# A change to a kernel

A Trainium2 kernel in raw Bass. Each change is traced through the code before it is run; then its result is given, and at the end why.

## The inputs

From the reference program:

~~~python
D_MODEL = 1024
BATCH = 1
SEQ = 256
DEPTH = 1
DEC_BATCH = 8
DEC_SEQ = 4
PAST_LEN = 2048
PAGE_SIZE = 128
H_A = 4
DK_A = 128
DV_A = 128
D_A = H_A * DK_A
DV_TOT_A = H_A * DV_A
HGRN_CHUNK = 64
H_B = 8
HD_B = 64
D_B = H_B * HD_B
LORA_W = 64
LORA_A = 64
LORA_G = 128
RW_START = 2 * D_A + 2 * DV_TOT_A
RW_COLS = 3 * D_B + LORA_W + LORA_A + LORA_G
GATE_START = RW_START + RW_COLS
D_IN = GATE_START + 2 * D_MODEL
N_EXPERTS = 32
TOP_K = 4
D_FF = 1024
SWIGLU_LIMIT = 7.0
SWIGLU_ALPHA = 1.702
MOE_BLOCK = 128
EPS = 1e-6
RWKV_GN_EPS = 64e-5
kernel_name = "hgrn2_rwkv7_gated_moe_decode_step"
_drawn_inputs = setup_inputs
def setup_inputs(seed: int = 0) -> dict:
    key = jax.random.key(seed)
    ks = jax.random.split(key, 32)
    def nrm(k, shape, scale):
        return jax.random.normal(k, shape, jnp.float32) * scale
    return {
        "x_prompt": nrm(ks[0], (BATCH, SEQ, D_MODEL), 1.0),
        "x_sample": nrm(ks[1], (DEC_BATCH, DEC_SEQ, D_MODEL), 1.0),
        "state_hgrn": nrm(ks[2], (DEPTH, DEC_BATCH, H_A, DK_A, DV_A), 0.5),
        "state_rwkv": nrm(ks[3], (DEPTH, DEC_BATCH, H_B, HD_B, HD_B), 0.3),
        "state_shift": nrm(ks[4], (DEPTH, DEC_BATCH, D_MODEL), 1.0),
        "norm1_w": 1.0 + nrm(ks[5], (DEPTH, D_MODEL), 0.02),
        "w_in": nrm(ks[6], (DEPTH, D_MODEL, D_IN), D_MODEL ** -0.5),
        "hgrn_lb_logits": nrm(ks[7], (DEPTH + 1, D_A), 0.5),
        "hgrn_gnorm_w": 1.0 + nrm(ks[8], (DEPTH, DV_A), 0.02),
        "rwkv_mu": jax.random.uniform(ks[9], (DEPTH, RW_COLS), jnp.float32),
        "rwkv_w0": nrm(ks[10], (DEPTH, D_B), 0.5),
        "rwkv_w2": nrm(ks[11], (DEPTH, LORA_W, D_B), 0.5 * LORA_W ** -0.5),
        "rwkv_a0": nrm(ks[12], (DEPTH, D_B), 0.1),
        "rwkv_a2": nrm(ks[13], (DEPTH, LORA_A, D_B), 0.5 * LORA_A ** -0.5),
        "rwkv_g2": nrm(ks[14], (DEPTH, LORA_G, D_B), LORA_G ** -0.5),
        "rwkv_k_k": 0.85 + nrm(ks[15], (DEPTH, D_B), 0.02),
        "rwkv_k_a": 1.0 + nrm(ks[16], (DEPTH, D_B), 0.02),
        "rwkv_r_k": nrm(ks[17], (DEPTH, H_B, HD_B), 0.1),
        "rwkv_ln_w": 1.0 + nrm(ks[18], (DEPTH, D_B), 0.02),
        "rwkv_ln_b": nrm(ks[19], (DEPTH, D_B), 0.02),
        "w_branch_a": nrm(ks[20], (DEPTH, DV_TOT_A, D_MODEL), DV_TOT_A ** -0.5),
        "w_branch_b": nrm(ks[21], (DEPTH, D_B, D_MODEL), D_B ** -0.5),
        "w_out": nrm(ks[22], (DEPTH, D_MODEL, D_MODEL), D_MODEL ** -0.5),
        "norm2_w": 1.0 + nrm(ks[23], (DEPTH, D_MODEL), 0.02),
        "router_w": nrm(ks[24], (DEPTH, D_MODEL, N_EXPERTS), D_MODEL ** -0.5),
        "router_b": nrm(ks[25], (DEPTH, N_EXPERTS), 0.01),
        "expert_w_gu": nrm(ks[26], (DEPTH, N_EXPERTS, D_MODEL, 2 * D_FF), D_MODEL ** -0.5),
        "expert_b_gu": nrm(ks[27], (DEPTH, N_EXPERTS, 2 * D_FF), 0.01),
        "expert_w_down": nrm(ks[28], (DEPTH, N_EXPERTS, D_FF, D_MODEL), D_FF ** -0.5),
        "expert_b_down": nrm(ks[29], (DEPTH, N_EXPERTS, D_MODEL), 0.01),
        "final_norm_w": 1.0 + nrm(ks[30], (D_MODEL,), 0.02),
    }
def setup_inputs(seed=0):
    import zlib
    import numpy as np
    out = dict(_drawn_inputs(seed))
    spreads = {}
    factors = {'rwkv_k_k': 3.53, 'expert_b_gu': 8.0, 'expert_b_down': 8.0, 'final_norm_w': 2.764}
    for name, (base, spread) in spreads.items():
        noise = np.random.default_rng([zlib.crc32(name.encode()), seed]).standard_normal(out[name].shape)
        drawn = base * np.exp(spread * noise) if base else spread * noise
        out[name] = __import__('jax').numpy.asarray(drawn.astype(out[name].dtype))
    for name, factor in factors.items():
        out[name] = (out[name] * factor).astype(out[name].dtype)
    return out
~~~

## The kernel

This version passes the check below. Parts that the changes do not touch are left out, as marked.

~~~python
from contextlib import ExitStack
import concourse.bass as bass
from concourse import mybir
P = 128
F32 = mybir.dt.float32
I32 = mybir.dt.int32
BF16 = mybir.dt.bfloat16
U32 = mybir.dt.uint32
ALU = mybir.AluOpType
ACT = mybir.ActivationFunctionType
AX = mybir.AxisListType
D = 1024
KT = D // P
NP_, NS = 256, 32
NB, TS = 8, 4
NT = NP_ + NS
NX = NT + NB
TILES = [(0, 128), (128, 128), (256, 32)]
HA, DA = 4, 128
HB, DB = 8, 64
DR = HB * DB
C = 32
NC_P = NP_ // C
FM = 4 * NT
NE, TOPK = 32, 4
DFF = 1024
EPS = 1e-6
GN_EPS = 64e-5
LIMIT, ALPHA = 7.0, 1.702
W_SCALE = -0.6065306597126334
SLOTS = 64
OVER = (NT * TOPK) // (SLOTS + 1)
BLOCKS = NE + OVER
TABS = BLOCKS + 2
TW = 7
RING, CH = 12, 2048
RING_MIX = 4
CPC = 256
N_IN = 23
MIX_CHUNKS = N_IN + 4 + 4
ECH = 12
def bcast(ap, shape):
    return ap.to_broadcast(shape)
def layer_kernel(nc, x_prompt, x_sample, state_hgrn, state_rwkv, state_shift, norm1_w, w_in, hgrn_lb_logits,
# ... lines 45 to 49 left out
    with ctx:
        def sb(name, cols, dt=F32, rows=P):
            return ctx.enter_context(nc.sbuf_tensor(name, [rows, cols], dt))
        def sem(name):
            return ctx.enter_context(nc.semaphore(name))
# ... lines 55 to 57 left out
        def take(n):
            a = arena[:, at[0]:at[0] + n]
            at[0] += n
            return a
# ... lines 62 to 66 left out
        before = take(128)
# ... lines 68 to 91 left out
        xnT = take(KT * NX)
        fm = [take(FM) for _ in range(12)]
        tm = take(4 * 3 * 512)
        hiT, hgT, vT, gT = (tm[:, i * 1536:(i + 1) * 1536] for i in range(4))
        scratch = ring[:, RING_MIX * CH:]
        PL, HR, ZR = scratch[:, 0:5952], scratch[:, 5952:11072], scratch[:, 11072:16384]
# ... lines 98 to 122 left out
        bank = [ctx.enter_context(nc.psum_tensor(f"bank{i}", [P, 512], F32)) for i in range(8)]
        late = sb("late", 136)
        lt = [0]
        def ltake(n):
            a = late[:, lt[0]:lt[0] + n]
            lt[0] += n
            return a
# ... lines 130 to 150 left out
        def rtake(n):
            a = arena[:, rt[0]:rt[0] + n]
            rt[0] += n
            return a
# ... lines 155 to 162 left out
        bt = ctx.enter_context(nc.sbuf_tensor("block_table", [1, 64], I32))
        nblk = ctx.enter_context(nc.sbuf_tensor("block_count", [1, 2], I32))
        i8 = ctx.enter_context(nc.sbuf_tensor("expert_index", [P, 24], U32))
        braw = arena[:, off_lora:off_lora + 2 * DFF]
        bdn = arena[0:NE, off_lnw:off_lnw + D]
        bgu3 = fm[6][:, 0:DFF].bitcast(BF16)
# ... lines 169 to 175 left out
        smp_dram = nc.dram_tensor("smp_dram", [HB, NB, TS, 6, DB], F32, kind="Internal").ap()
        ysm_dram = nc.dram_tensor("ysm_dram", [2, HB, NB, TS, 32], F32, kind="Internal").ap()
        names = {}
        def S(name):
            if name not in names:
                names[name] = sem(name)
            return names[name]
        counts = {}
        def done(ins, name):
            ins.then_inc(S(name), 1)
            counts[name] = counts.get(name, 0) + 1
            return counts[name]
        def done_wait(eng, ins, name):
            eng.wait_ge(S(name), done(ins, name))
        ring_loaded = [sem(f"ring_loaded{i}") for i in range(RING_MIX)]
        w_loaded = [sem(f"w_loaded{c}") for c in range(KT)] + ring_loaded
        w_used = sem("w_used")
        v_in = w_in[0].rearrange("(k p) c -> p k c", p=P)
        HGRN0, RW0, GATE0 = 0, 2048, 3840
        starts = [RW0 + CPC * i for i in range(7)] + [CPC * i for i in range(8)] + [GATE0 + CPC * i for i in range(8)]
        ba, bb, wo = (w.rearrange("(k p) c -> p k c", p=P) for w in (w_branch_a[0], w_branch_b[0], w_out[0]))
        def mix_chunk(n):
            s = n % RING_MIX if n < N_IN + 6 else n - (N_IN + 6) + RING_MIX
            slot = ring[:, s * CH:(s + 1) * CH]
            if n < N_IN:
                return slot.rearrange("p (k c) -> p k c", k=KT), v_in[:, :, starts[n]:starts[n] + CPC]
            n -= N_IN
            src, k0 = [(ba, 0), (ba, 2), (bb, 0), (bb, 2), (wo, 0), (wo, 2), (wo, 4), (wo, 6)][n]
            return slot.rearrange("p (k c) -> p k c", k=2), src[:, k0:k0 + 2, :]
        v_gu = expert_w_gu[0].rearrange("e (k p) c -> e p k c", p=P)
        v_dn = expert_w_down[0].rearrange("e (k p) c -> e p k c", p=P)
        def w_slot(c):
            s = c + RING_MIX if c < KT else c - KT
            return ring[:, s * CH:(s + 1) * CH]
        def w_load(eng, e, c):
            if c < KT:
                eng.dma_start(w_slot(c), v_gu[bass.ds(e, 1), :, c, :].rearrange("e p c -> (e p) c")).then_inc(w_loaded[c], 16)
            else:
                k = 2 * (c - KT)
                eng.dma_start(w_slot(c).rearrange("p (k c) -> p k c", k=2),
                              v_dn[bass.ds(e, 1), :, k:k + 2, :].rearrange("e p k c -> (e p) k c")).then_inc(w_loaded[c], 16)
        def w_wait(c, i):
            mixer = int(c < 2) if c < KT else len(range(c - KT, MIX_CHUNKS - 2, RING_MIX))
            return i * 16 + 16 * (mixer + 1)
        def acc(t, half):
            return bank[2 + 2 * t + half][:, :] if t < 2 else bank[7][NS * half:NS * half + NS, :]
        block = ctx.enter_context(nc.Block())
        def pj_after(n):
            return 2 * (n + 1) if n < 11 else 27 if n < 13 else 32 if n < 15 else 32 + 2 * (n - 14)
        E_BLOCK = 32
        @block.sync
        def _(sp):
            for t, (o, n) in enumerate(TILES):
                src = x_prompt[0, o:o + n, :] if t < 2 else x_sample.rearrange("b t d -> (b t) d")
                sp.dma_start(xs[0:n, t, :], src).then_inc(S(f"x_loaded{t}"), 16)
            sp.dma_start(xn[NS:NS + NB, 2, :], state_shift[0]).then_inc(S("shift_loaded"), 16)
            sp.dma_start(norm_bc, norm1_w.partition_broadcast(P)).then_inc(S("norm_loaded"), 16)
            for n in list(range(N_IN + 4)) + [N_IN + 6, N_IN + 7, N_IN + 4, N_IN + 5]:
                if n == N_IN + 6:
                    sp.wait_ge(S("oa_done"), 3)
                    for t, (o, rows) in enumerate(TILES):
                        src = x_prompt[0, o:o + rows, :] if t < 2 else x_sample.rearrange("b t d -> (b t) d")
                        sp.dma_start(xr[0:rows, t, :], src).then_inc(S("xr_loaded"), 16)
                    sp.dma_start(norm_bc, norm2_w.partition_broadcast(P)).then_inc(S("norm_loaded"), 16)
                    sp.wait_ge(S("rws_out"), 32)
                if n >= RING_MIX and n < N_IN + 6:
                    m = n - RING_MIX
                    if m < N_IN:
                        sp.wait_ge(S("pj_done"), pj_after(m))
# ... lines 245 to 248 left out
                dst, src = mix_chunk(n)
                sp.dma_start(dst, src).then_inc(ring_loaded[n % RING_MIX] if n < N_IN + 6 else w_loaded[n - N_IN - 6], 16)
            sp.wait_ge(S("ob_var"), 3)
            for x in (0, 2, 3):
                sp.dma_start(braw[NE * x:NE * x + NE, :], expert_b_gu[0]).then_inc(S("braw_loaded"), 16)
            sp.wait_ge(S("merged"), 8)
            sp.dma_start(bdn, expert_b_down[0]).then_inc(S("bdn_loaded"), 16)
            sp.wait_ge(S("rwp_out"), 16)
            sp.wait_ge(S("ysm_st"), 32)
            for c in range(2, KT):
                w_load(sp, 0, c)
            sp.wait_ge(S("wo_done"), 3)
            for c in [0, 1] + list(range(KT, ECH)):
                w_load(sp, 0, c)
            sp.wait_ge(S("xn_done"), 6)
            sp.dma_start(norm_bc, final_norm_w.partition_broadcast(P)).then_inc(S("norm_loaded"), 16)
            sp.wait_ge(S("blocks"), 1)
            with sp.Fori(0, sp.value_load(nblk[0:1, 1:2], min_val=NE - 1, max_val=TABS - 2)) as i:
                e = sp.value_load(bt[0:1, bass.ds(i + 1, 1)], min_val=0, max_val=NE - 1)
                for c in range(ECH):
                    sp.wait_ge(w_used, i * ECH + (c + 1))
                    w_load(sp, e, c)
            for t, (o, rows) in enumerate(TILES):
                sp.wait_ge(S("xn_done"), 6 + t + 1)
                dst = y_prompt[0, o:o + rows, :] if t < 2 else y_sample.rearrange("b t d -> (b t) d")
                sp.dma_start(dst, xr[0:rows, t, :]).then_inc(S("y_out"), 16)
            sp.wait_ge(S("shift_out"), 32)
# ... lines 276 to 278 left out
            sp.wait_ge(S("y_out"), 48)
        @block.tensor
        def _(pe):
            mm = nc.tensor.matmul
            def chunk_ready(n):
                if n < N_IN + 6:
                    pe.wait_ge(ring_loaded[n % RING_MIX], 16 * (n // RING_MIX + 1))
                else:
                    pe.wait_ge(w_loaded[n - N_IN - 6], 16)
            pe.wait_ge(S("ident"), 1)
            for t, (o, n) in enumerate(TILES):
                pe.wait_ge(S("xn_done"), t + 1)
                if t == 2:
                    pe.wait_ge(S("shift_loaded"), 16)
                rows = n if t < 2 else NS + NB
                for k in range(KT):
                    b = bank[2 * t + k // 4] if t < 2 else bank[4]
                    c = (k % 4) * 128 if t < 2 else k * 40
                    i = nc.tensor.transpose(b[:, c:c + rows], xn[0:rows, t, k * P:(k + 1) * P], ident[0:rows, 0:rows])
                    if k % 4 == 3 and (t < 2 or k == 7):
                        done(i, "xT_done")
            xv = xnT.rearrange("p (k t) -> p k t", k=KT)
            def project(k, n, j, cols):
                slot, _ = mix_chunk(n)
                b = bank[k % 4] if k < E_BLOCK else bank[k % 2]
                for kt in range(KT):
                    i = mm(b[:, 0:cols], slot[:, kt, j * P:(j + 1) * P], xv[:, kt, 0:cols], start=(kt == 0), stop=(kt == KT - 1))
                done(i, "pj_done")
            def bank_free(k):
                if k >= E_BLOCK:
                    pe.wait_ge(S("pj_evac"), max(E_BLOCK, k - 1))
                elif k >= 4:
                    pe.wait_ge(S("pj_evac"), k - 3)
# ... lines 312 to 383 left out
            def f4(a, h, o, n):
                return a[:, h * NT + o:h * NT + o + n]
# ... lines 386 to 454 left out
            AR = arena[:, off3 + 5 * FM:off3 + 7 * FM].rearrange("p (a t) -> p a t", a=2)
# ... lines 456 to 459 left out
            def gate_tile():
                k = gate_k[0]
                if k >= E_BLOCK + 16:
                    return
                gate_k[0] += 1
                n = 15 + (k - E_BLOCK) // 2
                if k % 2 == 0:
                    chunk_ready(n)
                bank_free(k)
                project(k, n, k % 2, NT)
            for u in range(4):
# ... lines 471 to 543 left out
                for c in range(4):
                    r = slice(C * c, C * c + C)
                    for hh in range(4):
                        h, s, hp = 4 * G + hh, 64 * (hh % 2), hh // 2
                        W, TA = wta[r, hh * P:hh * P + 64], wta[r, hh * P + 64:(hh + 1) * P]
# ... lines 549 to 583 left out
            def gated_T(t, src, b):
                rows = TILES[t][1]
                for q in range(4):
                    i = nc.tensor.transpose(b[:, q * P:q * P + rows], src[0:rows, t * 512 + q * P:t * 512 + (q + 1) * P],
                                            ident[0:rows, 0:rows])
                done(i, "gated_T")
# ... lines 590 to 593 left out
            for br in range(2):
# ... lines 595 to 601 left out
                for j in range(KT):
# ... lines 603 to 609 left out
                    done(i, "branch")
            pe.wait_ge(S("xr_loaded"), 48)
            pe.wait_ge(S("rwp_end"), 1)
            for t, (o, rows) in enumerate(TILES):
# ... lines 614 to 629 left out
            def x2_T(t):
                rows = TILES[t][1]
                pe.wait_ge(S("xn_done"), 3 + t + 1)
                if t == 1:
                    pe.wait_ge(S("x2T_evac"), 2)
                for k in range(KT):
                    b, c = (bank[k // 4], (k % 4) * P) if t < 2 else (bank[6], k * NS)
                    i = nc.tensor.transpose(b[:, c:c + rows], x2[0:rows, t, k * P:(k + 1) * P], ident[0:rows, 0:rows])
                    if k % 4 == 3 and (t < 2 or k == 7):
                        done(i, "x2T")
            def logits(t):
                o, rows = TILES[t]
                for kt in range(KT):
                    i = mm(bank[0][0:rows, t * NE:(t + 1) * NE], x2T[:, kt * NT + o:kt * NT + o + rows],
                           rw_sb[:, kt * NE:(kt + 1) * NE], start=(kt == 0), stop=(kt == KT - 1))
                return i
# ... lines 646 to 667 left out
            def pick():
                for t, (o, rows) in enumerate(TILES):
                    for h in range(2):
                        i = mm(bank[6][64 * h:64 * h + 64, :], sel[0:rows, t * SLOTS:(t + 1) * SLOTS],
                               x2[0:rows, t, h * 512:(h + 1) * 512], start=(t == 0), stop=(t == 2), skip_group_check=True)
                i.then_inc(S("picked"), 1)
            def pick_T():
                for q in range(4):
                    i = nc.tensor.transpose(bank[6][:, q * P:(q + 1) * P], xg[:, q * P:(q + 1) * P], ident)
                i.then_inc(S("picked_T"), 1)
            def lhs_cols(a, kt):
                c = (kt % 4) * P + SLOTS * (kt // 4)
                return a[:, c:c + SLOTS]
            def b_down(t):
                o, rows = TILES[t]
                for h in range(2):
                    mm(acc(t, h), wT[:, o:o + rows], bdn[:, h * 512:(h + 1) * 512], start=False, stop=True, skip_group_check=True)
            def add(t):
                o, rows = TILES[t]
                for h in range(2):
                    i = mm(acc(t, h), GT[:, o:o + rows], yo[:, h * 512:(h + 1) * 512], start=False, stop=True,
                           skip_group_check=True)
                return i
            pe.wait_ge(S("weights_ready"), 1)
            for t, (o, rows) in enumerate(TILES):
                i = nc.tensor.transpose(bank[0][0:NE, o:o + rows], wte[0:rows, t * NE:(t + 1) * NE], ident[0:rows, 0:rows])
            done(i, "wT")
            pe.wait_ge(S("sel_ready"), 1)
            pick()
            pe.wait_ge(S("bdn_loaded"), 16)
            pe.wait_ge(S("wT_evac"), 1)
            b_down(0)
            pe.wait_ge(S("xg_evac"), 1)
            pick_T()
            b_down(1)
            b_down(2)
            pe.wait_ge(S("bgu3"), 1)
            pe.wait_ge(S("blocks"), 1)
            pairs = pe.value_load(nblk[0:1, 0:1], min_val=NE // 2, max_val=TABS // 2)
            with pe.Fori(0, pairs) as i:
                for x in range(2):
                    pe.wait_ge(S("rows_evac"), i * 2 + x + 1)
                    if x == 1:
                        for t, (o, rows) in enumerate(TILES):
                            ins = nc.tensor.transpose(bank[6][:, o:o + rows], gsel[0:rows, t * P:(t + 1) * P], ident[0:rows, 0:rows])
                        ins.then_inc(S("gt_T"), 1)
                    for c in range(KT):
                        pe.wait_ge(w_loaded[c], i * 32 + (w_wait(c, 0) + 16 * x))
                        if c == 6:
                            if x == 0:
                                pe.wait_ge(S("gsel_ready"), i + 1)
                            for q in (0, 2, 1, 3):
                                mm(bank[q % 2][64 * (q // 2):64 * (q // 2) + 64, :], ind[:, x * SLOTS:(x + 1) * SLOTS],
                                   bgu3[:, q * 512:(q + 1) * 512], start=False, stop=False, skip_group_check=True)
                        for q in (0, 2, 1, 3):
                            if c == 0 and q == 1:
                                pe.wait_ge(S("y_evac"), i * 4 + 2 * x + 2)
                            ins = mm(bank[q % 2][64 * (q // 2):64 * (q // 2) + 64, :], lhs_cols(xT, c),
                                     w_slot(c)[:, q * 512:(q + 1) * 512], start=(c == 0), stop=(c == KT - 1), skip_group_check=True)
                        ins.then_inc(w_used, 1)
                    pe.wait_ge(S("sel_ready"), i * 2 + x + 2)
                    pe.wait_ge(S("gt_evac"), i + 1 + x)
                    pick()
                    if x == 0:
                        for t in range(3):
                            ins = add(t)
                        ins.then_inc(S("added"), 1)
                        pe.wait_ge(S("xg_evac"), i * 2 + 2)
                        pick_T()
                    pe.wait_ge(S("act_ready"), i * 2 + x + 1)
                    for q in range(4):
                        ins = nc.tensor.transpose(bank[0][:, q * P:(q + 1) * P], act_s[:, q * P:(q + 1) * P], ident)
                    ins.then_inc(S("actT"), 1)
                    if x == 1:
                        pe.wait_ge(S("xg_evac"), i * 2 + 3)
                        pick_T()
                    pe.wait_ge(S("actT_evac"), i * 2 + x + 1)
                    for c in range(KT, ECH):
                        pe.wait_ge(w_loaded[c], i * 32 + (w_wait(c, 0) + 16 * x))
                        for kk in range(2):
                            kt = 2 * (c - KT) + kk
                            for h in range(2):
                                ins = mm(bank[1][64 * h:64 * h + 64, :], lhs_cols(actT, kt), w_slot(c)[:, kk * D + h * 512:kk * D + (h + 1) * 512],
                                         start=(kt == 0), stop=(kt == KT - 1), skip_group_check=True)
                        ins.then_inc(w_used, 1)
            pe.wait_ge(S("y_evac"), pairs * 4 + 2)
            for t in range(3):
                done(add(t), "wo_done")
        @block.scalar
        def _(act):
            def fn(out, in_, f, **kw):
                return nc.scalar.activation(out, in_, f, **kw)
            nc.scalar.preload_act_table_set("natural_log_exp_and_others")
            r = 0
            for a in (rwkv_mu[0], rwkv_w0[0], rwkv_a0[0], rwkv_k_k[0], rwkv_k_a[0], None, hgrn_lb_logits[0], hgrn_lb_logits[1]):
# ... lines 763 to 766 left out
            act.dma_start(gn_bc, hgrn_gnorm_w.partition_broadcast(P)).then_inc(S("par_loaded"), 16)
            xv = xnT.rearrange("p (k t) -> p k t", k=KT)
            for t, (o, n) in enumerate(TILES):
                act.wait_ge(S(f"x_loaded{t}"), 16)
# ... lines 771 to 802 left out
            def recip(a):
                done_wait(act, fn(a, a, ACT.Ln, bias=ones[0:a.shape[0], 0:1]), "act_step")
                done(fn(a, a, ACT.Exp, scale=-1.0), "recip")
# ... lines 806 to 810 left out
            def evac_qf(k):
                act.wait_ge(S("pj_done"), k + 1)
                b, q = bank[k % 4][:, 0:NT], (k - 14) % 4
                cols = slice(q * NT, (q + 1) * NT)
                if k < 18:
                    fn(fm[10][:, cols], b, ACT.Copy)
                    i = fn(fm[11][:, cols], b, ACT.Exp, scale=-1.0)
                else:
                    i = fn(z0[:, cols], b, ACT.Exp, scale=-1.0)
                done(i, "pj_evac")
            def evac_ig(k):
                act.wait_ge(S("pj_done"), k + 1)
                dst, m = (hiT, hgT)[(k - 22) // 5], (k - 22) % 5
                if m < 4:
                    c = (m % 2) * 512 + CPC * (m // 2)
                    i = fn(dst[:, c:c + CPC], bank[k % 4][:, 0:CPC], ACT.Copy)
                else:
                    for x in range(2):
                        c = 1024 + CPC * x
                        i = fn(dst[0:NS, c:c + CPC], bank[k % 4][NS * x:NS * x + NS, 0:CPC], ACT.Copy)
                done(i, "pj_evac")
# ... lines 832 to 907 left out
            def gate_evac():
                k = gate_k[0]
                gate_k[0] += 1
                g = k - E_BLOCK
                act.wait_ge(S("pj_done"), k + 1)
                done(fn(gate[g // 4][:, (g % 4) * NT:(g % 4 + 1) * NT], bank[k % 2][:, 0:NT], ACT.Exp, scale=-1.0), "pj_evac")
# ... lines 914 to 932 left out
            def ob_rstd(n3, t):
                r = slice(0, TILES[t][1])
                act.wait_ge(S("ob_var"), n3 + 1)
                done_wait(act, fn(st2[r, 72 + 8 * t:80 + 8 * t], st2[r, 48 + 8 * t:56 + 8 * t], ACT.Ln, scale=1.0 / DB,
                                  bias=epsc[r, 1:2]), "act_step")
                done(fn(st2[r, 72 + 8 * t:80 + 8 * t], st2[r, 72 + 8 * t:80 + 8 * t], ACT.Exp, scale=-0.5), "ob_rstd")
# ... lines 939 to 972 left out
            def evac_T(br, dst):
                for t, (o, rows) in enumerate(TILES):
                    act.wait_ge(S("gated_T"), 3 * br + t + 1)
                    done(fn(dst.rearrange("p (q t) -> p q t", q=4)[:, :, o:o + rows],
                            bank[5 + t].rearrange("p (q t) -> p q t", q=4)[:, :, 0:rows], ACT.Copy), "gated_T_evac")
# ... lines 978 to 996 left out
            def x2_evac(t):
                for k0 in (0, 4) if t < 2 else (0,):
                    act.wait_ge(S("x2T"), 2 * t + k0 // 4 + 1)
                    if t < 2:
                        i = fn(x2v[:, k0:k0 + 4, 128 * t:128 * t + 128], bank[k0 // 4].rearrange("p (k t) -> p k t", k=4), ACT.Copy)
                    else:
                        i = fn(x2v[:, :, NP_:NT], bank[6][:, 0:KT * NS].rearrange("p (k t) -> p k t", k=KT), ACT.Copy)
                    done(i, "x2T_evac")
# ... lines 1005 to 1013 left out
            done(fn(gk, gk, ACT.Exp), "gk_exp")
            act.wait_ge(S("wT"), 1)
            fn(wT, bank[0][0:NE, 0:NT], ACT.Copy).then_inc(S("wT_evac"), 1)
            act.wait_ge(S("picked"), 1)
            fn(xg, bank[6][:, :], ACT.Copy).then_inc(S("xg_evac"), 1)
            act.wait_ge(S("picked_T"), 1)
            fn(xT, bank[6][:, :], ACT.Copy).then_inc(S("rows_evac"), 1)
            act.wait_ge(S("blocks"), 1)
            nc.scalar.preload_act_table_set("sigmoid_and_others")
            with act.Fori(0, act.value_load(nblk[0:1, 0:1], min_val=NE // 2, max_val=TABS // 2)) as i:
                for x in range(2):
                    if x == 1:
                        act.wait_ge(S("gt_T"), i + 1)
                        act.wait_ge(S("added"), i + 1)
                        fn(GT, bank[6][:, 0:NT], ACT.Copy).then_inc(S("gt_evac"), 1)
                    act.wait_ge(S("glu_ready"), i * 2 + x + 1)
                    fn(sig, glu, ACT.Sigmoid, scale=ALPHA).then_inc(S("sig_ready"), 1)
                    act.wait_ge(S("picked"), i * 2 + x + 2)
                    fn(xg, bank[6][:, :], ACT.Copy).then_inc(S("xg_evac"), 1)
                    def rows_T():
                        act.wait_ge(S("picked_T"), i * 2 + x + 2)
                        fn(xT, bank[6][:, :], ACT.Copy).then_inc(S("rows_evac"), 1)
                    if x == 0:
                        rows_T()
                    act.wait_ge(S("actT"), i * 2 + x + 1)
                    fn(actT, bank[0][:, :], ACT.Copy).then_inc(S("actT_evac"), 1)
                    if x == 1:
                        rows_T()
                    act.wait_ge(w_used, i * (2 * ECH) + ECH * (x + 1))
                    fn(yo[64 * x:64 * x + 64, 0:512], bank[1][0:64, :], ACT.Copy).then_inc(S("y_evac"), 1)
            nc.scalar.preload_act_table_set("natural_log_exp_and_others")
            for t in range(3):
                act.wait_ge(S("wo_done"), 3 + t + 1)
                residual_norm(t)
        @block.vector
        def _(dve):
            v = nc.vector
            def step(ins, name="dve_step"):
                done_wait(dve, ins, name)
            def pc(a, c):
                return a[:, c:c + 1]
            def quarter(a, q):
                return a[:, q * NT:(q + 1) * NT]
            dve.wait_ge(S("norm_loaded"), 16)
            for t, (o, n) in enumerate(TILES):
# ... lines 1059 to 1117 left out
            def chunk_last(a):
                a4 = a.rearrange("p (q t) -> p q t", q=4)
                return (a4[:, :, 0:NP_].rearrange("p q (c j) -> p q c j", j=C)[:, :, :, C - 1],
                        a4[:, :, NP_:NT].rearrange("p q (c j) -> p q c j", j=TS)[:, :, :, TS - 1])
# ... lines 1122 to 1134 left out
            def chunks(a):
                a4 = a.rearrange("p (q t) -> p q t", q=4)
                return (a4[:, :, 0:NP_].rearrange("p q (c j) -> p q c j", j=C),
                        a4[:, :, NP_:NT].rearrange("p q (c j) -> p q c j", j=TS))
# ... lines 1139 to 1165 left out
            def hg_mask(n3, t):
                dve.wait_ge(S("hg_scores"), n3 + 1)
                if t < 2:
                    i = v.tensor_tensor(aT.rearrange("p (h t) -> p h t", h=4), bank[3].rearrange("p (h t) -> p h t", h=4),
                                        bcast(incl.unsqueeze(1), [P, 4, P]), ALU.mult)
                else:
                    i = v.tensor_tensor(aT[0:NS, 0:P].rearrange("p (h t) -> p h t", h=4),
                                        bank[3][0:NS, 0:P].rearrange("p (h t) -> p h t", h=4),
                                        bcast(smask[0:NS, :].unsqueeze(1), [NS, 4, NS]), ALU.mult)
                step(i, "hg_a")
            def hg_states(t):
                if t:
                    dve.wait_ge(S("hg_o"), 1)
                for c in range(4):
                    g = 4 * t + c
                    dve.wait_ge(S("hg_kv"), g + 1)
                    for h in range(HA):
                        a, b = (g % 5) * 512 + h * P, ((g + 1) % 5) * 512 + h * P
                        i = v.scalar_tensor_tensor(out=sH[:, b:b + P], in0=sH[:, a:a + P], scalar=pc(gamH, h * 16 + g),
                                                   in1=bank[4 + c][:, h * P:(h + 1) * P], op0=ALU.mult, op1=ALU.add)
                    step(i, "hg_state")
# ... lines 1187 to 1209 left out
            def heads(a, t, n, h=HB):
                return a[0:n, t * 512:(t + 1) * 512].rearrange("p (h c) -> p h c", h=h)
            def gate_a(t):
                n = TILES[t][1]
                c = slice(t * 512, (t + 1) * 512)
                dve.wait_ge(S("oa_in"), 1)
                step(v.tensor_tensor(hgT[0:n, c], hgT[0:n, c], sgT[0:n, c], ALU.mult))
                step(v.tensor_tensor(heads(hgT, t, n, HA), heads(hgT, t, n, HA), bcast(gn_bc[0:n, :].unsqueeze(1), [n, HA, DA]), ALU.mult))
                for h in range(HA):
                    a = slice(t * 512 + h * DA, t * 512 + (h + 1) * DA)
                    i = v.scalar_tensor_tensor(out=oH[0:n, a], in0=oH[0:n, a], scalar=stat[0:n, 24 + 4 * t + h:25 + 4 * t + h],
                                               in1=hgT[0:n, a], op0=ALU.mult, op1=ALU.mult)
                step(i, "oa_done")
            def center_b(t):
                n = TILES[t][1]
                if t == 2:
                    dve.wait_ge(S("ysm_ld"), 32)
                y = heads(yO, t, n)
                sums, means = st2[0:n, 8 * t:8 * t + 8], st2[0:n, 24 + 8 * t:32 + 8 * t]
                step(v.tensor_reduce(sums, y, AX.X, ALU.add))
                step(v.tensor_scalar(means, sums, 1.0 / DB, None, ALU.mult))
                step(v.tensor_tensor(y, y, bcast(means.unsqueeze(2), [n, HB, DB]), ALU.subtract))
                step(v.tensor_tensor(sqy[0:n, :], yO[0:n, t * 512:(t + 1) * 512], yO[0:n, t * 512:(t + 1) * 512], ALU.mult))
                step(v.tensor_reduce(st2[0:n, 48 + 8 * t:56 + 8 * t], sqy[0:n, :].rearrange("p (h c) -> p h c", h=HB), AX.X, ALU.add),
                     "ob_var")
# ... lines 1235 to 1307 left out
            def onehot(out, c0, w, slots, weights=None):
                for t, (o, rows) in enumerate(TILES):
                    dst, src, s1 = out[0:rows, t * w + c0:t * w + c0 + SLOTS], ramp[0:rows, 0:SLOTS], slots[0:rows, t:t + 1]
                    if weights is None:
                        i = v.tensor_scalar(dst, src, s1, None, ALU.is_equal)
                    else:
                        i = v.tensor_scalar(dst, src, s1, weights[0:rows, t:t + 1], ALU.is_equal, ALU.mult)
                return i
            dve.wait_ge(S("norm_loaded"), 32)
            def norm_rows(n, dst):
                for t, (o, rows) in enumerate(TILES):
                    dve.wait_ge(S("rstd"), 3 * n + t + 1)
                    for h in range(2):
                        src = acc(t, h) if t < 2 else res2[0:rows, h * 512:(h + 1) * 512]
                        i = v.scalar_tensor_tensor(out=dst[0:rows, t, h * 512:(h + 1) * 512], in0=src, scalar=st3[0:rows, 12 + t:13 + t],
                                                   in1=norm_bc[0:rows, h * 512:(h + 1) * 512], op0=ALU.mult, op1=ALU.mult)
                    step(i, "xn_done")
            norm_rows(1, x2)
            dve.wait_ge(S("ramp"), 1)
            dve.wait_ge(S("logits"), 1)
            v.tensor_tensor(lg[0:NS, 64:96], bank[0][0:NS, 64:96], rb_bc[0:NS, :], ALU.add)
            step(v.tensor_tensor(lg[:, 0:64].rearrange("p (t e) -> p t e", t=2), bank[0][:, 0:64].rearrange("p (t e) -> p t e", t=2),
# ... lines 1330 to 1367 left out
            v.tensor_scalar(Ck[0:1, 0:OVER], ramp[0:1, 0:OVER], 2.0, ovend[0:1, NE - 1:NE], ALU.mult, ALU.is_lt)
            step(v.tensor_tensor(le3, bcast(ovend.unsqueeze(1), j3), bcast(ramp[:, 0:TABS - NE].unsqueeze(2), j3), ALU.is_le))
            step(v.tensor_reduce(btf[:, NE:TABS], le3, AX.X, ALU.add))
            v.tensor_reduce(gsum[0:1, 1:2], Ck[0:1, 0:OVER], AX.X, ALU.add)
            step(v.tensor_scalar(btf[:, 0:TABS], btf[:, 0:TABS], float(NE - 1), None, ALU.min))
            v.tensor_copy(bt[0:1, 0:TABS], btf[0:1, 0:TABS])
            v.tensor_scalar(nblk[0:1, 0:1], gsum[0:1, 1:2], float(NE // 2), None, ALU.add)
            step(v.tensor_scalar(nblk[0:1, 1:2], gsum[0:1, 1:2], 2.0, float(NE - 1), ALU.mult, ALU.add), "blocks")
            step(v.tensor_tensor(off_e, ovend, nov, ALU.subtract))
            step(v.scalar_tensor_tensor(out=off_e, in0=off_e, scalar=float(SLOTS), in1=ramp64[:, 0:NE], op0=ALU.mult, op1=ALU.subtract))
# ... lines 1378 to 1385 left out
            step(v.tensor_reduce(dest.rearrange("p (t k) -> p t k", t=3), M4, AX.X, ALU.add))
            b4 = [P, 3, TABS, TOPK]
            q4, in4, s4 = (a.rearrange("p (t b k) -> p t b k", t=3, b=TABS) for a in (qk, inb, sk))
            tab3 = tab.rearrange("p (b s) -> p s b", s=TW)
            step(v.tensor_tensor(q4, bcast(dest.rearrange("p (t k) -> p t k", t=3).unsqueeze(2), b4),
                                 bcast(ramp64[:, 0:TABS].unsqueeze(1).unsqueeze(3), b4), ALU.subtract))
            step(v.tensor_scalar(inb, qk, 0.0, None, ALU.is_ge))
            step(v.scalar_tensor_tensor(out=inb, in0=qk, scalar=float(SLOTS), in1=inb, op0=ALU.is_lt, op1=ALU.mult))
            step(v.scalar_tensor_tensor(out=sk, in0=qk, scalar=1.0, in1=inb, op0=ALU.add, op1=ALU.mult))
            step(v.tensor_reduce(tab3[:, 0:3, :], s4, AX.X, ALU.add))
            step(v.tensor_scalar(tab3[:, 0:3, :], tab3[:, 0:3, :], -1.0, None, ALU.add))
            step(v.tensor_tensor(s4, in4, bcast(gk3.unsqueeze(2), b4), ALU.mult))
            step(v.tensor_reduce(tab3[:, 3:6, :], s4, AX.X, ALU.add))
            step(v.tensor_scalar(tab3[:, 6, :], btf[:, 0:TABS], pmod, None, ALU.is_equal))
            LOOP_STEPS = 7
            with dve.Fori(0, dve.value_load(nblk[0:1, 0:1], min_val=NE // 2, max_val=TABS // 2)) as i:
                v.tensor_copy(gselc, tab[:, bass.ds(i * (2 * TW), 2 * TW)]).then_inc(S("loop_step"), 1)
                dve.wait_ge(S("loop_step"), i * LOOP_STEPS + 1)
                for x in range(2):
                    v.tensor_scalar(ind[:, x * SLOTS:(x + 1) * SLOTS], ones[:, 0:SLOTS],
                                    gselc[:, x * TW + 6:x * TW + 7], None, ALU.mult)
                    ins = onehot(gsel, x * SLOTS, P, gselc[:, x * TW:x * TW + 3], gselc[:, x * TW + 3:x * TW + 6])
                ins.then_inc(S("gsel_ready"), 1)
                dve.wait_ge(S("gsel_ready"), i + 1)
                for x in range(2):
                    dve.wait_ge(S("picked"), i * 2 + x + 1)
                    v.tensor_copy(selc, tab[:, bass.ds(i * (2 * TW) + TW * (x + 1), 3)]).then_inc(S("loop_step"), 1)
                    dve.wait_ge(S("loop_step"), i * LOOP_STEPS + 3 * x + 2)
                    onehot(sel, 0, SLOTS, selc).then_inc(S("sel_ready"), 1)
                    dve.wait_ge(S("sel_ready"), i * 2 + x + 2)
                    dve.wait_ge(w_used, i * (2 * ECH) + (ECH * x + KT))
                    for b in range(2):
                        ins = v.tensor_scalar(glu[:, b * 256:(b + 1) * 256], bank[b][:, 0:512:2], LIMIT, None, ALU.min)
# ... lines 1419 to 1421 left out
                    ins.then_inc(S("loop_step"), 1)
                    dve.wait_ge(S("loop_step"), i * LOOP_STEPS + 3 * x + 3)
                    v.scalar_tensor_tensor(out=lin, in0=lin, scalar=1.0, in1=glu, op0=ALU.add, op1=ALU.mult).then_inc(S("loop_step"), 1)
                    dve.wait_ge(S("loop_step"), i * LOOP_STEPS + 3 * x + 4)
                    dve.wait_ge(S("sig_ready"), i * 2 + x + 1)
                    v.tensor_tensor(act_s, lin, sig, ALU.mult).then_inc(S("act_ready"), 1)
                    dve.wait_ge(w_used, i * (2 * ECH) + ECH * (x + 1))
                    v.tensor_copy(yo[64 * x:64 * x + 64, 512:1024], bank[1][64:128, :]).then_inc(S("y_evac"), 1)
                    dve.wait_ge(S("act_ready"), i * 2 + x + 1)
            dve.wait_ge(S("norm_loaded"), 48)
            norm_rows(2, xr)
        @block.gpsimd
        def _(pool):
            g = nc.gpsimd
            def step(ins, name="pool_step"):
                done_wait(pool, ins, name)
            step(g.memset(epsc[:, 0:1], EPS), "eps")
            step(g.memset(ident, 0.0))
            step(g.affine_select(out=ident, in_=ident, compare_op=ALU.not_equal, fill=1.0, base=0, pattern=[[-1, P]],
# ... lines 1441 to 1457 left out
            def sel(out, op, base, pattern, mult, fill):
                return g.affine_select(out=out, in_=out, compare_op=op, fill=fill, base=base, pattern=pattern,
                                       channel_multiplier=mult)
            step(sel(before, ALU.is_gt, 0, [[1, P]], -1, 0.0))
# ... lines 1462 to 1506 left out
            def row_sums(out):
                w = DB // 2
                while w >= 1:
                    o = T3[:, :, 0:w] if w > 1 else out.unsqueeze(2)
                    step(g.tensor_tensor(o, T3[:, :, 0:w], T3[:, :, w:2 * w], ALU.add))
                    w //= 2
            def k_row(t, a):
                c = (t * 6 + a) * DB
                return bcast(vec_s[:, c:c + DB].unsqueeze(1), [P, 32, DB])
            def v_col(a):
                return bcast(a.unsqueeze(2), [P, 32, DB])
# ... lines 1518 to 1549 left out
            step(g.tensor_scalar(ramp64, ramp[:, 0:64], float(SLOTS), None, ALU.mult), "ramp")
            pool.wait_ge(S("braw_loaded"), 48)
            step(g.memset(bgu3[32:64, :], 0.0))
            step(g.tensor_copy(bgu3[0:32, :], braw[0:32, :]))
            step(g.tensor_copy(bgu3[64:128, :], braw[64:128, :]))
            for r in (slice(64, 128), slice(96, 128)):
                step(g.tensor_tensor(braw[r, :], braw[r, :], bgu3[r, :], ALU.subtract))
                i = g.tensor_copy(bgu3[r, :], braw[r, :])
                step(i, "bgu3" if r.start == 96 else "pool_step")
            pool.wait_ge(S("logits"), 1)
            g.memset(GT, 0.0).then_inc(S("gt_evac"), 1)
            for x in range(2):
                g.memset(yo[:, x * 512:(x + 1) * 512], 0.0).then_inc(S("y_evac"), 1)
_INS = ("x_prompt", "x_sample", "state_hgrn", "state_rwkv", "state_shift", "norm1_w", "w_in", "hgrn_lb_logits", "hgrn_gnorm_w",
# ... lines 1564 to 1566 left out
_OUTS = ((1, NP_, D), (NB, TS, D), (1, 1, HA, DA, DA), (1, 1, HB, DB, DB), (1, 1, D), (1, NB, HA, DA, DA), (1, NB, HB, DB, DB),
         (1, NB, D))
def kernel(**inputs):
# ... lines 1570 to 1575 left out
    for name in _INS:
        a = _np.ascontiguousarray(inputs[name])
        arrays[f"in_{name}_dram"] = a
        args.append(nc.dram_tensor(f"in_{name}_dram", a.shape, _mybir.dt.from_np(a.dtype), kind="ExternalInput").ap())
    for i, shape in enumerate(_OUTS):
        args.append(nc.dram_tensor(f"out_{i}_dram", shape, _mybir.dt.float32, kind="ExternalOutput").ap())
# ... lines 1582 to 1585 left out
~~~

## The check

Each version is built for the chip and then run in the instruction-level simulator with its race detector on. The run must end, and the outputs must be finite and agree with the reference within bounds. A version can fail by a data race, a semaphore race, a deadlock, NaN or inf, wrong values, a read of memory that it has not written, or a refusal by the build. The simulator fills memory that was never written with NaN and refuses most reads of bytes that still belong to an earlier tile.

## Change 1, to the kernel above

~~~diff
--- before.py
+++ after.py
@@ -207,9 +207,12 @@
         def w_slot(c):
             s = c + RING_MIX if c < KT else c - KT
             return ring[:, s * CH:(s + 1) * CH]
-        def w_load(eng, e, c):
+        extra = [tm[:, 0:CH], braw, xnT[:, 0:CH]]
+        def w_at(c, second):
+            return extra[c] if second and c < len(extra) else w_slot(c)
+        def w_load(eng, e, c, second=False):
             if c < KT:
-                eng.dma_start(w_slot(c), v_gu[bass.ds(e, 1), :, c, :].rearrange("e p c -> (e p) c")).then_inc(w_loaded[c], 16)
+                eng.dma_start(w_at(c, second), v_gu[bass.ds(e, 1), :, c, :].rearrange("e p c -> (e p) c")).then_inc(w_loaded[c], 16)
             else:
                 k = 2 * (c - KT)
                 eng.dma_start(w_slot(c).rearrange("p (k c) -> p k c", k=2),
@@ -260,10 +263,18 @@
             sp.wait_ge(S("wo_done"), 3)
             for c in [0, 1] + list(range(KT, ECH)):
                 w_load(sp, 0, c)
+            w_load(sp, 1, 0, True)
             sp.wait_ge(S("xn_done"), 6)
             sp.dma_start(norm_bc, final_norm_w.partition_broadcast(P)).then_inc(S("norm_loaded"), 16)
+            sp.wait_ge(S("bgu3"), 1)
+            w_load(sp, 1, 1, True)
+            sp.wait_ge(S("logits"), 1)
+            w_load(sp, 1, 2, True)
+            for c in range(len(extra), ECH):
+                sp.wait_ge(w_used, c + 1)
+                w_load(sp, 1, c)
             sp.wait_ge(S("blocks"), 1)
-            with sp.Fori(0, sp.value_load(nblk[0:1, 1:2], min_val=NE - 1, max_val=TABS - 2)) as i:
+            with sp.Fori(1, sp.value_load(nblk[0:1, 1:2], min_val=NE - 1, max_val=TABS - 2)) as i:
                 e = sp.value_load(bt[0:1, bass.ds(i + 1, 1)], min_val=0, max_val=NE - 1)
                 for c in range(ECH):
                     sp.wait_ge(w_used, i * ECH + (c + 1))
@@ -702,9 +713,7 @@
             b_down(1)
             b_down(2)
             pe.wait_ge(S("bgu3"), 1)
-            pe.wait_ge(S("blocks"), 1)
-            pairs = pe.value_load(nblk[0:1, 0:1], min_val=NE // 2, max_val=TABS // 2)
-            with pe.Fori(0, pairs) as i:
+            def pe_pair(i, first=False):
                 for x in range(2):
                     pe.wait_ge(S("rows_evac"), i * 2 + x + 1)
                     if x == 1:
@@ -723,7 +732,7 @@
                             if c == 0 and q == 1:
                                 pe.wait_ge(S("y_evac"), i * 4 + 2 * x + 2)
                             ins = mm(bank[q % 2][64 * (q // 2):64 * (q // 2) + 64, :], lhs_cols(xT, c),
-                                     w_slot(c)[:, q * 512:(q + 1) * 512], start=(c == 0), stop=(c == KT - 1), skip_group_check=True)
+                                     w_at(c, first and x == 1)[:, q * 512:(q + 1) * 512], start=(c == 0), stop=(c == KT - 1), skip_group_check=True)
                         ins.then_inc(w_used, 1)
                     pe.wait_ge(S("sel_ready"), i * 2 + x + 2)
                     pe.wait_ge(S("gt_evac"), i + 1 + x)
@@ -750,6 +759,11 @@
                                 ins = mm(bank[1][64 * h:64 * h + 64, :], lhs_cols(actT, kt), w_slot(c)[:, kk * D + h * 512:kk * D + (h + 1) * 512],
                                          start=(kt == 0), stop=(kt == KT - 1), skip_group_check=True)
                         ins.then_inc(w_used, 1)
+            pe_pair(0, True)
+            pe.wait_ge(S("blocks"), 1)
+            pairs = pe.value_load(nblk[0:1, 0:1], min_val=NE // 2, max_val=TABS // 2)
+            with pe.Fori(1, pairs) as i:
+                pe_pair(i)
             pe.wait_ge(S("y_evac"), pairs * 4 + 2)
             for t in range(3):
                 done(add(t), "wo_done")
@@ -1020,7 +1034,7 @@
             fn(xT, bank[6][:, :], ACT.Copy).then_inc(S("rows_evac"), 1)
             act.wait_ge(S("blocks"), 1)
             nc.scalar.preload_act_table_set("sigmoid_and_others")
-            with act.Fori(0, act.value_load(nblk[0:1, 0:1], min_val=NE // 2, max_val=TABS // 2)) as i:
+            def act_pair(i):
                 for x in range(2):
                     if x == 1:
                         act.wait_ge(S("gt_T"), i + 1)
@@ -1041,6 +1055,9 @@
                         rows_T()
                     act.wait_ge(w_used, i * (2 * ECH) + ECH * (x + 1))
                     fn(yo[64 * x:64 * x + 64, 0:512], bank[1][0:64, :], ACT.Copy).then_inc(S("y_evac"), 1)
+            act_pair(0)
+            with act.Fori(1, act.value_load(nblk[0:1, 0:1], min_val=NE // 2, max_val=TABS // 2)) as i:
+                act_pair(i)
             nc.scalar.preload_act_table_set("natural_log_exp_and_others")
             for t in range(3):
                 act.wait_ge(S("wo_done"), 3 + t + 1)
@@ -1398,7 +1415,7 @@
             step(v.tensor_reduce(tab3[:, 3:6, :], s4, AX.X, ALU.add))
             step(v.tensor_scalar(tab3[:, 6, :], btf[:, 0:TABS], pmod, None, ALU.is_equal))
             LOOP_STEPS = 7
-            with dve.Fori(0, dve.value_load(nblk[0:1, 0:1], min_val=NE // 2, max_val=TABS // 2)) as i:
+            def dve_pair(i):
                 v.tensor_copy(gselc, tab[:, bass.ds(i * (2 * TW), 2 * TW)]).then_inc(S("loop_step"), 1)
                 dve.wait_ge(S("loop_step"), i * LOOP_STEPS + 1)
                 for x in range(2):
@@ -1428,6 +1445,9 @@
                     dve.wait_ge(w_used, i * (2 * ECH) + ECH * (x + 1))
                     v.tensor_copy(yo[64 * x:64 * x + 64, 512:1024], bank[1][64:128, :]).then_inc(S("y_evac"), 1)
                     dve.wait_ge(S("act_ready"), i * 2 + x + 1)
+            dve_pair(0)
+            with dve.Fori(1, dve.value_load(nblk[0:1, 0:1], min_val=NE // 2, max_val=TABS // 2)) as i:
+                dve_pair(i)
             dve.wait_ge(S("norm_loaded"), 48)
             norm_rows(2, xr)
         @block.gpsimd
~~~

### Trace

1. The diff in order.
 - Helpers: `extra` names `tm[:, 0:CH]`, `braw`, `xnT[:, 0:CH]`. `w_at` selects them for chunks 0 to 2 when `second` is set. `w_load` gains `second`, with the same `w_loaded[c]` increment.
 - Sync: issues expert 1 chunk 0 after expert 0's loads, chunk 1 after `bgu3`, chunk 2 after `logits`, and chunks 3 to 11 behind `w_used`. The dynamic loop starts at 1.
 - Tensor: the body becomes `pe_pair`. Pair 0 is unrolled ahead of the `blocks` wait, and its right-hand operand is `w_at(c, first and x == 1)`.
 - Scalar and vector: pair 0 is unrolled and the loops start at 1.

2. Trip counts. Let g be the extra pair count. `nblk[0,0]` = 16+g and `nblk[0,1]` = 2g+31. With g = 0, sync loads block 0, then block 1 statically, then i = 1..30 loads blocks 2..31. That makes 32 blocks. Tensor runs pair 0 and then pairs 1..15, also 32 blocks. A middle trip, sync i = 7, loads block 8 from `bt[8]`. The last, i = 30, loads `bt[31]`. The counts match.

3. Is expert 1 the right constant for block 1? The expert 0 constant was there already. The lines that fill `btf[:, 0:NE]` are left out, but `btf[:, NE:TABS]` alone receives the overflow blocks, which fits one base block for each of the 32 experts. Nothing printed contradicts it.

4. Semaphore values in the unrolled pairs, i = 0. Vector: `loop_step` reaches 1, then 2, 3, 4 for x = 0 and 5, 6, 7 for x = 1, so `LOOP_STEPS` = 7 holds for i = 1, whose first wait is 8. Tensor `y_evac`: waits 2 and 4 for i = 0, 6 and 8 for i = 1. Two memsets give the first 2. Scalar `picked`: 2 and 3, then 4 and 5. All formulas take an integer i unchanged.

5. Does sync hang on the static chunks 3 to 11? It waits `w_used` 4 to 12. Those come from block 0, whose twelve chunks of expert 0 were all issued before. Block 0 needs `rows_evac`, `gsel_ready`, `sel_ready`, `y_evac` and `act_ready`, none produced by sync. The final `norm_bc` load is issued before these waits, so vector's `norm_loaded` 48 is reachable. Tensor no longer waits `blocks` before pair 0, but `gsel_ready` at c == 6 and `sel_ready` after it come from vector code behind `blocks`. The value load still has its own wait. No cycle appears.

6. Slots reused later. Block 2 (i = 1) writes `w_slot(0)` after `w_used` >= 13. Count 13 is block 1 chunk 0, after block 0's read of that slot (count 1). Chunk 3 of block 1 goes to the ring slot after `w_used` >= 4, the matmuls of block 0 chunk 3. The Trainium skill's TensorE page states that matmuls complete in program order, so that count covers the read. These reuses close.

7. The extra buffers. `braw` is [128, 2048] fp32, equal to `CH`. Pool reads it until the step named `bgu3`, each earlier step being waited on, and sync waits `bgu3` first. `xnT[:, 0:CH]` is loaded after `logits`. Who else lies in those bytes is in left-out lines, but that wait follows the matmuls reading `x2T`. `tm[:, 0:CH]` covers `hiT` and 512 columns of `hgT`. Printed users, such as `gate_a`, precede the merge that `wo_done` 3 implies. Later tenants of `tm` are in left-out allocation lines and are not guessed at. Shapes [128, 2048] match both the DMA source and the `q * 512` slices.

8. The waits on `w_loaded`. In the old code, the second expert's load of chunk c was preceded by `sp.wait_ge(w_used, i * ECH + (c + 1))`. That count needs tensor to have passed its wait for expert 0's chunk c, so the increments of the two loads were ordered around the wait. For chunks 0 to 2 the diff drops that wait for the second load. Does another line replace it?

9. Chunk 0. `w_loaded[0]` receives 16 from mixer chunk N_IN+6, and `wo_done` 3 follows the use of that. Then sync issues `w_load(sp, 0, 0)` and, after chunks 1 and 8 to 11, `w_load(sp, 1, 0, True)` with no wait in between. Tensor's block 0 waits `w_wait(0, 0)` = 0 + 16*(1+1) = 32. The value is 16 with two DMAs in flight, each adding up to 16. The value 32 can be made of 16 from expert 0, 16 from expert 1, or a mixture. The block 1 wait for 48 needs both in full and is sound. The wait for 32 is not.

10. Does issue on one queue order them? The Trainium skill's DMA page says completion is not FIFO per issuing engine, and warns that two in-flight DMAs sharing one semaphore let a wait pass before the earlier one has landed. It asks for one semaphore per in-flight slot. The destinations differ (`w_slot(0)` in the ring, `tm`), so no overwrite restores the order. Tensor could read `w_slot(0)` while expert 0's chunk is still landing.

11. Chunk 1. Expert 1's copy waits `xn_done` 6 and `bgu3`. `xn_done` comes from vector norms and `bgu3` from pool's work on biases. Neither waits on `w_loaded[1]`. The wait for 32 is again open to both. Chunk 2: expert 0 was issued after `ysm_st`, the wait is 16, and expert 1 is issued after `logits`. `logits` needs `x2` and `rw_sb`, not `w_loaded[2]`, so it has the same fault, though with a longer gap. Chunks 3 to 11 keep `w_used` and are ordered.

12. Other shared counters for comparison. `xr_loaded` 48 and `braw_loaded` 48 wait for the complete totals, which is sound. `norm_loaded` is stepped behind `xn_done` 6, after vector's wait for 32. So the partial wait in step 9 is a new kind of access, not one the kernel already has.

13. Weighing. The missing order holds on every schedule: nothing between the two chunk 0 loads observes the first one's completion. The detector should report increments of `w_loaded[0]` that can each meet tensor's wait for 32. The possible unordered read of the ring slot is a consequence of the same fault, and in ordinary timing the values may come out right. An overlap of `tm` with a hidden tenant is only possible. Forecast: a semaphore race on `w_loaded[0]`, with `w_loaded[1]` and `w_loaded[2]` alike.

Verdict before the run: it fails with a semaphore race (chance of passing: 8 in 100).

### Result

The version failed with a semaphore race.

~~~text
SemaphoreRace: PE (I-2090) waits for semaphore $104 w_loaded0 >= 32, which can be met by SP (I-135) (incremented it to 32) and also by SP (I-141) (incremented it to 48): on hardware the wait may pass after either.
~~~

## Trying a fix

Step 9 found this fault: PE (I-2090) waits `w_loaded0` >= 32, met by SP (I-135), expert 0's load ending at 32, or by SP (I-141), expert 1's load ending at 48. Step 11's chunks 1 and 2 share it, so the wait goes into `w_load`.

~~~diff
--- before.py
+++ after.py
@@ -212,4 +212,6 @@
             return extra[c] if second and c < len(extra) else w_slot(c)
         def w_load(eng, e, c, second=False):
+            if second:
+                eng.wait_ge(w_loaded[c], w_wait(c, 0))
             if c < KT:
                 eng.dma_start(w_at(c, second), v_gu[bass.ds(e, 1), :, c, :].rearrange("e p c -> (e p) c")).then_inc(w_loaded[c], 16)
~~~

Sync now waits for 32, 32 and 16 on the three semaphores before each early load, so its increment comes after the ones tensor's block 0 waits count. Totals and later waits stay unchanged. Each awaited load is already issued and needs no tensor work, so no cycle appears. The early loads still precede block 0's use. The remaining risk is a hidden overlap of `tm` or `xnT` with a live tile, since their later tenants are left out. Chance of passing: 76 in 100.

The patched version passed the check.

The pass confirms that ordering each early load behind its predecessor's landing satisfies the check; it was not run on a chip. The patch cures the fault. It gives up having both copies of one chunk in flight, and sync's `norm_bc` load now also queues behind expert 0's chunk 0. "The early loads still precede block 0's use" is not guaranteed: no wait puts them before tensor's block 0 matmuls. Chunks 1 and 2 were not tested alone.

## Why change 1 failed

The rule is that an increment which a wait did not count is safe when it is ordered after the wait, or after the increments that the wait counted. The early loads had neither order. The DMA page of the Trainium skill gives the chip's reason: two DMAs in flight on one semaphore can fill the count before the earlier one has landed.

Before the change, `sp.wait_ge(w_used, i * ECH + (c + 1))` gave the first order, since that count follows tensor's own wait on the chunk. The patch gives the second. By that page a chip could let tensor read `w_slot(0)` while expert 0's weights are still landing; not run.

The trace in hindsight. The forecast before the run was right. Steps 8 and 9 decided it, and step 10 gave the chip rule.

Step 11 extends the fault to chunks 1 and 2. The message names only `w_loaded0`, but the printed lines show the same missing order for both, and the patched version guards all three.

Steps 3 and 7 leaned on left-out lines, the expert order in `btf` and the tenants of `tm` and `xnT`. The patched version keeps the same three buffers and the constant expert 1, which settles those doubts for the check.

To carry over. When a DMA load is hoisted past the wait that followed its predecessor's use, check whether both loads increment one semaphore, whether a consumer waits for the lower count, and whether one of the rule's two orders still holds. A separate destination buffer does not remove that race.
